# A change to a kernel

A Trainium2 kernel in Tile. Each change is traced through the code before it is run; then its result is given, and at the end why.

## The inputs

From the reference program:

~~~python
D_MODEL = 1024
BATCH = 1
SEQ = 256
DEPTH = 2
N_EVEN = (DEPTH + 1) // 2
N_ODD = DEPTH // 2
HEAD_DIM = 64
NEG = -1e30
BIG = 1e30
NORM_EPS = 1e-6
N_BUCKETS = 32
MAX_DISTANCE = 1024
N_BIAS_HEADS = 8
NSA_HEADS = 8
NSA_KV_HEADS = 2
NSA_GROUP = NSA_HEADS // NSA_KV_HEADS
CMP_LEN = 32
CMP_STRIDE = 16
CMP_HIDDEN = 256
SLC_BLOCK = 64
SLC_TOPN = 16
NSA_WINDOW = 512
NSA_QBLOCK = 128
MOBA_HEADS = 8
MOBA_BLOCK = 256
MOBA_TOPK = 3
MOBA_QBLOCK = 32
MLA_HEADS = 4
MLA_Q_RANK = 256
MLA_KV_RANK = 128
MLA_NOPE = 128
MLA_ROPE = 64
MLA_V = 128
ROPE_THETA = 10000.0
DENSE_QBLOCK = 128
SWA_HEADS = 8
SWA_KV_HEADS = 2
SWA_GROUP = SWA_HEADS // SWA_KV_HEADS
SWA_WINDOW = 128
SWA_QBLOCK = 128
N_EXPERTS = 16
N_GROUPS = 4
EXPERTS_PER_GROUP = N_EXPERTS // N_GROUPS
TOP_K = 2
D_EXPERT = 512
MOE_BLOCK = 256
ADA_INIT = 0.5
EVEN_WIDTHS = (NSA_HEADS * HEAD_DIM,) + (NSA_KV_HEADS * HEAD_DIM,) * 6 + (3 * NSA_HEADS,) + (MOBA_HEADS * HEAD_DIM,) * 3
EVEN_IN = sum(EVEN_WIDTHS)
~~~

The reference program's inputs, by name, type and shape:

~~~text
x: float32 [1, 256, 1024]
c: float32 [1, 1024]
rel_table: float32 [32, 8]
router_w: float32 [1024, 16]
router_b: float32 [16]
final_norm: float32 [1024]
norm_mix: float32 [2, 1024]
norm_ffn: float32 [2, 1024]
ada_w: float32 [2, 1024, 6144]
ada_b: float32 [2, 6144]
moe_w_gate: float32 [2, 16, 1024, 512]
moe_w_up: float32 [2, 16, 1024, 512]
moe_w_down: float32 [2, 16, 512, 1024]
ev_w_in: float32 [1, 1024, 2840]
ev_w_out: float32 [1, 1024, 1024]
nsa_pos_k: float32 [1, 32, 64]
nsa_pos_v: float32 [1, 32, 64]
nsa_ck_w1: float32 [1, 2048, 256]
nsa_ck_w2: float32 [1, 256, 64]
nsa_cv_w1: float32 [1, 2048, 256]
nsa_cv_w2: float32 [1, 256, 64]
od_w_in: float32 [1, 1024, 1216]
od_w_out: float32 [1, 1024, 1024]
mla_q_norm: float32 [1, 256]
mla_kv_norm: float32 [1, 128]
mla_w_q_up: float32 [1, 256, 768]
mla_w_kv_up: float32 [1, 128, 1024]
swa_sinks: float32 [1, 8]
~~~

## The kernel

This version passes the check below. Parts that the changes do not touch are left out, as marked.

~~~python
import math
from contextlib import ExitStack, nullcontext
import numpy as np
import concourse.bass as bass
import concourse.tile as tile
from concourse import mybir
from concourse._compat import with_exitstack
F32 = mybir.dt.float32
F32R = mybir.dt.float32r
BF16 = mybir.dt.bfloat16
I32 = mybir.dt.int32
AF = mybir.ActivationFunctionType
# ... lines 13 to 19 left out
CAP = 64
# ... lines 21 to 78 left out
    where, at = {}, 0
# ... lines 80 to 88 left out
def trunk(ctx, tc, ins, out):
    nc = tc.nc
    mm, vec, act, pool, sp = nc.tensor.matmul, nc.vector, nc.scalar, nc.gpsimd, nc.sync
    cp = ctx.enter_context(tc.tile_pool(name="cp", bufs=1))
    ring = ctx.enter_context(tc.tile_pool(name="ring", bufs=RING))
    rooms = ctx.enter_context(tc.tile_pool(name="rooms", bufs=EXTRA))
    big = ctx.enter_context(tc.tile_pool(name="big", bufs=1))
    hp = ctx.enter_context(tc.tile_pool(name="hp", bufs=2))
# ... lines 97 to 102 left out
    def bank(tag, shape, name=None):
# ... lines 104 to 110 left out
        elif len(shape) == 4:
# ... lines 112 to 121 left out
    def left(n, then, more):
        order[:] = ["wx"] * n + ["w"] * then + ["wx"] * more + ["w"] * (RING - then)
    def carve(*shapes):
        t, at, out = room(), 0, []
        for shape in shapes:
# ... lines 127 to 132 left out
            elif len(shape) == 3:
# ... lines 134 to 144 left out
        tiles = []
# ... lines 146 to 154 left out
    def load_chunks(parts, n, per, small=iter(())):
        tiles = []
        for c0 in range(0, n, per):
            t = slot(per, 2048 // per)
            parts(t, c0)
# ... lines 160 to 172 left out
    def evac(o, i, scale=None):
# ... lines 174 to 179 left out
        elif scale is None:
# ... lines 181 to 236 left out
    GATE = {}
# ... lines 238 to 261 left out
            GATE[v] = big.tile([P, D], F32, name="GATE", tag="GATE")
# ... lines 263 to 292 left out
        for i, at in enumerate(todo):
# ... lines 294 to 318 left out
    def warm(func, after):
        act.activation(w4.tile([1, 1], F32, tag="warm", name="warm", bufs=1), after[0:1, 0:1], func, scale=0.0)
# ... lines 321 to 328 left out
        line = wk.tile([P, 512], F32, tag="adac", name="line")[0:8, 0:384]
# ... lines 330 to 450 left out
    def attend(wk, jobs, between):
# ... lines 452 to 502 left out
        before = None
        stages = [(j, t) for j in jobs for t in range(2)]
        sc = scores(*stages[0])
        for i, (j, t) in enumerate(stages):
            ahead = scores(*stages[i + 1]) if i + 1 < len(stages) else None
            now = exponents(j, t, sc)
            if before is not None:
                weights(*before)
            between()
            if before is not None:
                outputs(*before)
            before, sc = now, ahead
        weights(*before)
        between()
        outputs(*before)
# ... lines 518 to 792 left out
    def moe(cp, wk, layer, norm, end):
# ... lines 794 to 875 left out
        def gather(XG, n, o):
            for k in range(8):
# ... lines 878 to 881 left out
                if k % 2:
                    act.activation(XG[:, k, :], b, AF.Identity, bias=sh[:, k:k + 1], scale=fa[:, k:k + 1])
                else:
                    vec.tensor_scalar(XG[:, k, :], b, fa[:, k:k + 1], sh[:, k:k + 1], ALU.mult, ALU.add)
# ... lines 886 to 901 left out
        def gate_up(XG, c0, parts, Wg, Wu):
            out = []
            for W, tag in ((Wg, "mm"), (Wu, "sc")):
                b = bank(tag, [P, 512])
                put = in_line()
                for k in range(8):
                    for a, at in parts:
                        put(b[at], XG[:, k, c0 + at.start:c0 + at.stop], W[a][k], start=k == 0, stop=k == 7)
# ... lines 910 to 918 left out
            tb = bank("tp", [P, 4, P])
            hk = hid.rearrange("p (k m) -> p k m", k=4)
            for k in range(4):
                nc.tensor.transpose(tb[:, k, :], hk[:, k, :], ident)
            hT = wk.tile([P, 4, P], F32, tag="hT", name="hT", bufs=1)
            act.copy(hT, tb)
            return hT
        def by_slot(o, w, n, put):
            st = bank("tp", [P, 512])
            tt = st[:, 0:256].rearrange("p (t s) -> p t s", t=2)
            for t in range(2):
                nc.tensor.transpose(tt[:, t, :], o[:, t].bitcast(F32), ident)
            for t in range(2):
                mm(st[:, 256:256 + n], o[:, t].bitcast(F32), w[:, t], start=t == 0, stop=t == 1)
            put(tt, st[:, 256:256 + n])
        def row_tiles():
            return ada_tile(), wk.tile([P, 2, 512], F32R, tag="yg", name="yg")
        def split_rows(v, yg, eng):
            act.copy(yg[:, 0, :], v)
            split_sub(eng, yg[:, 1, :], v, yg[:, 0, :])
        def combine(OT, yg, sl):
            for t in range(2):
                cb = bank("tp", [P, sl.stop - sl.start])
                for i, x in enumerate(yg):
                    mm(cb, OT[:, t, :], x, start=i == 0, stop=i == 1)
                vec.tensor_tensor(X[:, t, sl], X[:, t, sl], cb, ALU.add)
        def down(put, parts, y, hT, Wd, k, half):
            for a, at in parts:
                put(y[at], hT[:, k, at], Wd[a][k][:, 512 * half:512 * half + 512], start=k == 0, stop=k == 3)
        def rows_of(y, w, sl, parted=True):
            v, yg = row_tiles()
            n = sl.stop - sl.start
            v, yg = v[:, 0:n], yg[:, :, 0:n]
            vec.scalar_tensor_tensor(v, y, w, gate[:, sl], ALU.mult, ALU.mult)
            if not parted:
                return [v]
            split_rows(v, yg, vec)
            return [yg[:, 0], yg[:, 1]]
        def load_experts(nm, experts, k, tiles=None, queue=sp, fine=False):
            out = [[] for _ in experts]
            for h in range(2):
                for i, e in enumerate(experts):
                    t = tiles.pop(0) if tiles else slot(4, 512)
                    v = ins[nm][layer][bass.ds(e, 1)].rearrange("o (p k) f -> p (o k) f", k=k)
                    n = k // 2
                    t = t.rearrange("p a b -> p (a b)").rearrange("p (k f) -> p k f", k=n)
                    if not (fine and h):
                        queue.dma_start(t, v[:, n * h:n * h + n, :])
                    out[i].append((t, n))
            for k0 in range(0, n if fine else 0, 2):
                for x, e in zip(out, experts):
                    v = ins[nm][layer][bass.ds(e, 1)].rearrange("o (p k) f -> p (o k) f", k=k)
                    queue.dma_start(x[1][0][:, k0:k0 + 2, :], v[:, n + k0:n + k0 + 2, :])
            return [Rows(x) for x in out]
        def load_both(nm, e0):
            v = ins[nm][layer][e0:e0 + 2].rearrange("a (p k) f -> p a k f", k=8)
            tiles = []
            for k in range(0, 8, 2):
                t = slot(4, 512).rearrange("p (a k) f -> p a k f", a=2)
                sp.dma_start(t, v[:, :, k:k + 2, :])
                tiles.append(t)
            return [Rows([(t[:, a], 2) for t in tiles]) for a in range(2)]
        def pick_tile():
            return wk.tile([P, 2, 256], F32R, tag="pick", name="pick")
        def picked(groups, pos):
            o = pick_tile()
            places, at = [x for g in groups for x in GROUPS[g]], 0
            while places:
                p0, m = places[0]
                n = 1
                while n < len(places) and places[n] == (p0 + n, m):
                    n += 1
                pick(o[:, :, at:at + n * m * BLOCK], pos[:, :, p0:p0 + n], m * BLOCK)
                at += n * m * BLOCK
                places = places[n:]
            return o, at
        def gathered(o, n):
            XG = hp.tile([P, 8, n], F32, tag="HT", name="XG")
            gather(XG, n, o)
            return o, XG
# ... lines 999 to 1005 stand in the diff
                first = sum(len(g) for g in GROUPS[:i])
                self.owner = const("owner")[:, first:first + self.n]
                es = list(range(self.p0, self.p0 + self.n))
                if i:
                    es = [load_value(ex_p[:, e:e + 1], [(ET.SP, ET.Pool)[self.after]], NE - 1) for e in es]
                self.es = es
                self.Wd = None
            def hidden(self):
                names = ("moe_w_gate", "moe_w_up")
                if self.first:
                    W = [load_both(nm, self.p0) for nm in names]
                else:
                    W = [load_experts(nm, self.es, 8, queue=(sp, pool)[self.after], fine=self.last and nm == names[1])
                         for nm in names]
                self.hid = gate_up(self.XG, self.c0, self.parts, *W)
            def slots(self):
                self.OT = wk.tile([P, 2, P], F32R, tag="OT", name="OT")
                self.w = wk.tile([P, 1], F32, tag="w", name="w")
                def put(tt, wb):
                    act.copy(self.OT, tt)
                    junk = wk.tile([P, 3], F32, tag="wj", name="wj")[:, 0:self.n]
                    vec.tensor_tensor_reduce(out=junk, in0=wb, in1=self.owner, scale=1.0, scalar=0.0, op0=ALU.mult,
                                             op1=ALU.add, accum_out=self.w)
                by_slot(self.o[:, :, self.c0:self.c0 + 128], placed[:, 2:4, self.p0:self.p0 + self.n], self.n, put)
            def turn(self):
                self.hT = transposed(self.hid)
            def load_down(self):
                if self.Wd is not None:
                    return
                if not self.last:
                    self.Wd = load_experts("moe_w_down", self.es, 4, queue=(sp, pool)[self.after])
                    return
                src = [ins["moe_w_down"][layer][bass.ds(e, 1)].rearrange("o (p k) f -> p (o k) f", k=4) for e in self.es]
                self.Wd = []
                for sl, step in zip(end.pieces, (2, 4, 2)):
                    n = sl.stop - sl.start
                    if n == 512:
                        tiles = [slot(4, n) for _ in range(2)]
                    else:
                        tile_ = slot(8, n)
                        tiles = [tile_[:, 0:4], tile_[:, 4:8]]
                    for k in range(0, 4, step):
                        for t, v in zip(tiles, src):
                            sp.dma_start(t[:, k:k + step], v[:, k:k + step, sl])
                    self.Wd.append(tiles)
            def rows(self):
                self.load_down()
                halves = [slice(0, 512), slice(512, 1024)]
                y = [bank("o", [P, 512]) for _ in range(2)]
                put = in_line()
                for k in range(4):
                    for h in range(2):
                        down(put, self.parts, y[h], self.hT, self.Wd, k, h)
                rows = [rows_of(y[h], self.w, halves[h]) for h in range(2)]
                late.extend([lambda h=h: combine(self.OT, rows[h], halves[h]) for h in range(2)])
            def finish(self):
                end.start()
                self.load_down()
                ahead = None
                for i, sl in enumerate(end.pieces):
                    y = bank("o", [P, sl.stop - sl.start])
                    put = in_line()
                    for k in range(4):
                        for a, at in self.parts:
                            put(y[at], self.hT[:, k, at], self.Wd[i][a][:, k, :], start=k == 0, stop=k == 3)
                    rows = rows_of(y, self.w, sl, i < 2)
                    if ahead is not None:
                        ahead()
                    if i < 2:
                        def ahead(i=i, sl=sl, rows=rows):
                            combine(self.OT, rows, sl)
                            end.piece(i, XH[1])
                end.store(self.OT, rows[0])
        NR = 7
        w_x = cp.tile([P, 1], F32, name="w_x")
        OT_x = cp.tile([P, 2, 2, P], F32R, name="OT_x")
        sides = [slice(0, 64), slice(64, 128)]
        def x_hidden(XG, W):
            hid = XG.rearrange("p k s -> p (k s)")[:, 0:256]
            g, u = bank("mm", [P, 256]), bank("sc", [P, 256])
            for w, b in zip(W, (g, u)):
                for k in range(8):
                    for h, at in enumerate(sides):
                        mm(b[at], XG[:, k, :], w[k][:, 256 * h:256 * h + 256], start=k == 0, stop=k == 7)
# ... lines 1090 to 1098 left out
        def x_transposed(XG, hid):
            hT = XG[:, 4:8, :]
# ... lines 1101 to 1122 left out
        placed = cp.tile([P, 6, 16], F32, name="placed")
        def places():
# ... lines 1125 to 1132 left out
            vec.scalar_tensor_tensor(key, route[:, 4, 0:n], 16.0, ids[:, 0:n], ALU.mult, ALU.add)
            wide = [P, n, n]
            more, here = (x[:, 0:n * n].rearrange("p (a b) -> p a b", b=n) for x in (ada_tile(), ada_tile()))
            vec.tensor_tensor(more, key.unsqueeze(1).to_broadcast(wide), key.unsqueeze(2).to_broadcast(wide), ALU.is_gt)
            rank = cp.tile([P, n], F32, name="rank")
            vec.tensor_reduce(rank, more, AX.X, ALU.add)
            vec.tensor_tensor(here, rank.unsqueeze(1).to_broadcast(wide), const("ranks").unsqueeze(2).to_broadcast(wide),
                              ALU.is_equal)
            for i in (5, 4, 0, 1, 2, 3):
                vec.tensor_tensor(more, route[:, i, 0:n].unsqueeze(1).to_broadcast(wide), here, ALU.mult)
                vec.tensor_reduce(placed[:, i, 0:n], more, AX.X, ALU.add)
                if i == 5:
                    vec.tensor_copy(ex_p[:, 0:n], placed[0:1, 5, 0:n])
            vec.tensor_copy(placed[:, :, n:16], route[:, :, n:16])
        at_x = cp.tile([P, 2, NR], F32, name="at_x")
        wt_x = cp.tile([P, 2, NR], F32, name="wt_x")
        ex_x = cp.tile([1, NR + 1], I32, name="ex_x")
        def rounds():
            pos, Wt, cnt, ids = placed[:, 0:2], placed[:, 2:4], placed[:, 4], placed[:, 5]
            over = cp.tile([P, 16], F32, name="over")
            vec.tensor_tensor(over, cnt, const("size"), ALU.subtract)
            need = cp.tile([P, 16], F32, name="need")
            vec.tensor_scalar(need, over, 0.0, None, ALU.is_gt)
            for r in (1, 2):
                vec.scalar_tensor_tensor(need, over, float(r * CAP), need, ALU.is_gt, ALU.add)
            upto = need
            for i in range(4):
                d = 1 << i
                nxt = cp.tile([P, 16], F32, name=f"upto{i}")
                vec.tensor_copy(nxt[:, 0:d], upto[:, 0:d])
                vec.tensor_tensor(nxt[:, d:16], upto[:, d:16], upto[:, 0:16 - d], ALU.add)
                upto = nxt
            before = cp.tile([P, 16], F32, name="before")
            vec.tensor_tensor(before, upto, need, ALU.subtract)
            number = cp.tile([P, NR], F32, name="number")
            vec.tensor_scalar(number, const("iota")[:, 0:NR], -1000.0, None, ALU.add)
            wide = lambda x: x.unsqueeze(1).to_broadcast([P, NR, 16])
            rn = number.unsqueeze(2).to_broadcast([P, NR, 16])
            here, tmp = (cp.tile([P, NR, 16], F32, tag=n, name=n) for n in ("here", "here_t"))
            vec.tensor_tensor(here, wide(before), rn, ALU.is_le)
            vec.tensor_tensor(tmp, wide(upto), rn, ALU.is_gt)
            vec.tensor_tensor(here, here, tmp, ALU.mult)
            def of(o, x):
                vec.tensor_tensor(tmp, here, wide(x), ALU.mult)
                vec.tensor_reduce(o, tmp, AX.X, ALU.add)
            skip, ex = (cp.tile([P, NR], F32, name=n) for n in ("skip", "ex"))
            of(ex, ids)
            vec.tensor_copy(ex_x[:, 0:NR], ex[0:1])
            vec.tensor_copy(ex_x[:, NR:NR + 1], upto[0:1, 15:16])
            vec.tensor_tensor(over, cnt, over, ALU.subtract)
            vec.scalar_tensor_tensor(over, before, -float(CAP), over, ALU.mult, ALU.add)
            of(skip, over)
            vec.scalar_tensor_tensor(skip, number, float(CAP), skip, ALU.mult, ALU.add)
            for t in range(2):
                of(wt_x[:, t], Wt[:, t])
                of(at_x[:, t], pos[:, t])
            vec.tensor_tensor(at_x, at_x, skip.unsqueeze(1).to_broadcast([P, 2, NR]), ALU.subtract)
        def round_(i, space, o, XG):
            e = load_value(ex_x[:, i:i + 1], [ET.SP], NE - 1)
            tiles = list(space)
            W = [load_experts(nm, [e], 8, tiles)[0] for nm in ("moe_w_gate", "moe_w_up")]
            Wd, = load_experts("moe_w_down", [e], 4, tiles)
            pick(o, at_x[:, :, i:i + 1].to_broadcast([P, 2, 2]), CAP)
            gather(XG, CAP, o)
            hid = x_hidden(XG, W)
            x_slots(o, wt_x[:, :, i:i + 1])
            for f in x_down(x_transposed(XG, hid), Wd):
                f()
        def rest():
            space = [slot(4, 512) for _ in range(6)]
            o = pick_tile()[:, :, 0:2 * CAP]
            XG = hp.tile([P, 8, CAP], F32, tag="HT", name="XG")
            n = load_value(ex_x[:, NR:NR + 1], [ET.PE, ET.Activation, ET.DVE, ET.SP], NR)
            def go(i):
                if i < NR:
                    with tc.If(n >= i + 1):
                        round_(i, space, o, XG)
                        go(i + 1)
            go(0)
        o, XG = gathered(*picked([0], route[:, 0:2]))
# ... lines 1213 to 1222 stand in the diff
            if p.last:
                end.load()
            p.hidden()
            if before is not None:
# ... lines 1227 to 1236 stand in the diff
            before = p
        flush()
        warm(AF.Sqrt, before.hid)
        if layer:
            before.finish()
        else:
            before.rows()
            flush()
    class Final:
        pieces = [slice(0, 512), slice(512, 768), slice(768, 1024)]
        def load(self):
            self.FN = hp.tile([P, D], F32, name="FN", tag="HT")
            act.dma_start(self.FN, ins["final_norm"].unsqueeze(0).to_broadcast([P, D]))
        def start(self):
            self.banks = [bank(tag, [P, 256]) for tag in ("mm", "sc")]
            for t, b in enumerate(self.banks):
                mm(b, ident, X[:, t, self.pieces[2]], start=True, stop=False, skip_group_check=True)
        def piece(self, i, junk):
            sl = self.pieces[i]
            if i == 0:
                self.ss = w4.tile([P, 2, 2], F32, tag="ssx", name="ssx")
                self.XO = big.tile([P, 2, D], F32, name="XO", tag="XN")
            for t in range(2):
                act.activation(junk[:, t, sl], X[:, t, sl], AF.Square, accum_out=self.ss[:, t, i:i + 1])
            for t in range(2):
                pool.tensor_tensor(self.XO[:, t, sl], X[:, t, sl], self.FN[:, sl], ALU.mult)
            if i == 1:
                self.ms = w4.tile([P, 2], F32, tag="rsx", name="ms")
                vec.tensor_tensor(self.ms, self.ss[:, :, 0], self.ss[:, :, 1], ALU.add)
                vec.tensor_scalar(self.ms, self.ms, 1.0 / D, EPS, ALU.mult, ALU.add)
        def store(self, OT, v):
            sl = self.pieces[2]
            r = w4.tile([P, 2], F32, tag="rsx", name="rsx")
            for t, b in enumerate(self.banks):
                mm(b, OT[:, t, :].bitcast(F32), v, start=False, stop=True, skip_group_check=True)
            for t, b in enumerate(self.banks):
                act.activation(X[:, t, sl], b, AF.Square, accum_out=r[:, t:t + 1])
                act.activation(r[:, t:t + 1], r[:, t:t + 1], AF.Sqrt, scale=1.0 / D, bias=self.ms[:, t:t + 1])
            for t in range(2):
                vec.reciprocal(r[:, t:t + 1], r[:, t:t + 1])
            for t, b in enumerate(self.banks):
                o, x, rt = out[0, t * P:(t + 1) * P, :], self.XO[:, t, :], r[:, t:t + 1]
                act.activation(x[:, 0:512], x[:, 0:512], AF.Copy, scale=rt)
                vec.scalar_tensor_tensor(x[:, sl], b, rt, self.FN[:, sl], ALU.mult, ALU.mult)
                vec.tensor_scalar(x[:, 512:768], x[:, 512:768], rt, None, ALU.mult)
                sp.dma_start(o[:, 512:1024], x[:, 512:1024])
                (sp, act)[t].dma_start(o[:, 0:512], x[:, 0:512])
    def odd_mixer(big, wk, OT, banks, CT, CM):
        cp = big
        w_in = ins["od_w_in"][0]
        QN_, KN = carve((4, S), (4, S))
        VM, QR, KR = carve((2, 4, P), (2, S), (1, 2, S))
        QA, KS, VS = carve((4, S), (1, 2, S), (1, 2, P))
        W0 = load_k8(w_in[:, 0:384], w_in[:, 1088:1216])
        W2 = load_k8(w_in[:, 960:1088], w_in[:, 384:448])
        Wqu = slot(2, 768)
        sp.dma_start(Wqu, ins["mla_w_q_up"][0].rearrange("(k p) f -> p k f", p=P))
        Wku = slot(1, 1024)
        sp.dma_start(Wku, ins["mla_w_kv_up"][0].rearrange("(k p) f -> p k f", p=P))
        W1 = load_k8(w_in[:, 448:960])
        HH = modulated(1, banks)
        QN = cp.tile([P, 3], F32, name="QN")
        qr = cp.tile([3, P], F32, name="qr")
        act.dma_start(qr[0:2], ins["mla_q_norm"].rearrange("o (k p) -> (o k) p", p=P))
        act.dma_start(qr[2:3], ins["mla_kv_norm"])
        b = bank("sc", [P, 3])
        nc.tensor.transpose(b, qr, ident[:3, :3])
        vec.tensor_copy(QN, b)
        BMR, BM = bias_rows(big)
        block_diag(KR)
        block_diag(KS)
        def put_c(t, b):
            evac(VS[:, 0, t, :], b[:, 384:512])
            cl = wk.tile([P, 384], F32, tag="cl", name="cl")
            r = rstd(b[:, 0:256], 256, cl[:, 0:256])
            vec.tensor_scalar(cl[:, 0:256], b[:, 0:256], r, None, ALU.mult)
            r = rstd(b[:, 256:384], 128, cl[:, 256:384])
            vec.tensor_scalar(cl[:, 256:384], b[:, 256:384], r, None, ALU.mult)
            tb = bank("tp", [P, 3, P])
            for k in range(3):
# ... lines 1317 to 1351 left out
        for i in range(2):
            b = bank("o", [P, S])
            for k in range(2):
                for a in range(2):
                    c0 = 192 * (2 * i + a) + 128
                    mm(b[64 * a:64 * a + 64], Wqu[:, k, c0:c0 + 64], CT[:, k, :], start=k == 0, stop=k == 1)
# ... lines 1358 to 1435 left out
        return big.tile([P, 8, S], F32, name="OT", tag="XN")
# ... lines 1437 to 1492 left out
~~~

## The check

Each version is built for the chip and then run in the instruction-level simulator with its race detector on. The run must end, and the outputs must be finite and agree with the reference within bounds. A version can fail by a data race, a semaphore race, a deadlock, NaN or inf, wrong values, a read of memory that it has not written, or a refusal by the build. The simulator fills memory that was never written with NaN and refuses most reads of bytes that still belong to an earlier tile. Tile gives a tile its slot at its first write; tiles of one tag take their slots in the order in which the code first writes them, while other ready work may be reordered; a deadlock over slots is found when the kernel is built.

## Change 1, to the kernel above

~~~diff
--- before.py
+++ after.py
@@ -999,7 +999,7 @@
         class Group:
             def __init__(self, i, o, XG, c0):
                 self.first, self.last = i == 0, (layer, i) == (1, len(GROUPS) - 1)
-                self.after = i == 4
+                self.after = i == 3
                 self.o, self.XG, self.c0 = o, XG, c0
                 self.p0, self.n = GROUPS[i][0][0], len(GROUPS[i])
                 self.parts = blocks(GROUPS[i])
@@ -1213,10 +1213,11 @@
         places()
         for h in range(2):
             vec.tensor_scalar(OT_x[:, h], ident.unsqueeze(1).to_broadcast([P, 2, P]), 0.0, None, ALU.mult)
-        before, c0 = None, 0
+        then = picked([1, 2], placed[:, 0:2])
+        before = None
         for i in range(len(GROUPS)):
-            p = Group(i, o, XG, c0)
-            if i == 4:
+            p = Group(i, o, XG, 128 * (i > 0 and i % 2 == 0))
+            if i == 3:
                 before.load_down()
                 flush()
                 rest()
@@ -1227,10 +1228,10 @@
                 before.rows()
             p.slots()
             p.turn()
-            c0 = 128 - c0 if i else 0
             if i % 2 == 0 and i < 5:
-                o, XG = gathered(*picked([i + 1, i + 2], placed[:, 0:2]))
-                c0 = 0
+                o, XG = gathered(*then)
+            elif i < 5:
+                then = picked([i + 2, i + 3], placed[:, 0:2])
             if i == 0:
                 rounds()
             flush()
~~~

### Trace

1. The hunks in order.
   - Hunk 1: `self.after = i == 3`. It picks the group whose expert registers load on Pool and whose gate, up and down weights go out on `pool` instead of `sp`.
   - Hunk 2a: `then = picked([1, 2], placed[:, 0:2])` before the loop. It touches tag "pick", `[P, 2, 256]` F32R.
   - Hunk 2b: the offset argument becomes `128 * (i > 0 and i % 2 == 0)`. It indexes columns of `XG` and `self.o`.
   - Hunk 2c: `rest()` runs at `i == 3`. It touches six ring slots, one "pick" tile, one "HT" tile and registers on PE, Activation, DVE and SP.
   - Hunk 3: the running `c0` goes. `gathered(*then)` runs at even `i < 5`, and `picked([i + 2, i + 3], ...)` at odd `i < 5`.

2. Does the offset keep its values? The last gather covers groups 5 and 6, so the loop has seven trips.
   - Old: trip 0 has 0, and a gather resets to 0 for trip 1. `128 - c0` gives 128 at trip 2. The sequence runs 0, 0, 128, 0, 128, 0, 128.
   - New: `i > 0` is False at 0, giving 0. Trips 1 to 6 give 0, 128, 0, 128, 0, 128.
   - The values are the same, and the product of 128 and a bool is a legal slice bound.

3. Does each trip get the right selection?
   - Trip 0 gathers the pre-loop [1, 2], used by trips 1 and 2.
   - Trip 1 picks [3, 4]; trip 2 gathers them for 3 and 4.
   - Trip 3 picks [5, 6]; trip 4 gathers them for 5 and 6.
   - Trip 5 fails `i < 5` in both branches.
   - The rebinding of `o, XG` still happens only at even trips, after `p.slots()`, so group 3 and group 4 share the [3, 4] pair.

4. Is `placed` written before the earlier pick? `places()` stands directly above in the context lines. It fills `placed[:, i, 0:n]` for all six rows and then the tail with `vec.tensor_copy(placed[:, :, n:16], route[:, :, n:16])`. The pick reads rows 0 and 1 afterwards, and Tile draws the dependency.

5. Are there enough "pick" slots? The `wk` pool's count is not printed. It can be bounded from the old code: at trip 4 `rest()` wrote its own pick tile while group 4 still needed the [3, 4] tile in `p.slots()`. Hence at least two slots exist. With two:
   - P0 ([0]) takes a slot, and P1 ([1, 2]) the other before the loop. Group 0 reads P0 in `slots()` of trip 0, which frees it.
   - P2 ([3, 4]) at trip 1 takes P0's slot. P1 is still live for `slots()` of trips 1 and 2.
   - R (in `rest`) at trip 3 takes P1's slot, whose last reader was group 2's `slots()` in trip 2.
   - P3 ([5, 6]) at the end of trip 3: P2 is live until group 4's `slots()`, and R is finished.

6. The sharp point is P3. Would it demand P2's slot and wait for a reader that comes later? Strict rotation would give P3 the slot of P2, and group 4's `by_slot(self.o...` would follow the blocked write. The allocator, however, takes slots from a free pool, with a release that depends on all accessors of the tile. R's accessors are `pick`, `gather` and `x_slots` inside `rest()`, all earlier in code than P3 and none depending on P3. R's slot is therefore free, and P3 goes there. At most two pick tiles are live at any point.

7. The "HT" tag has `bufs=2` in `hp`. At trip 2's end XG(3,4) takes the slot of XG(0), whose reader `gate_up` is past; XG(1,2) has had its last `hidden` in trip 2. At trip 3 `rest()` takes XG(1,2)'s slot. At trip 4's end XG(5,6) comes after group 4's `hidden`, with `rest`'s tile done. `FN` in the last trip of layer 1 finds a slot free. Two are live at most, so no wait is circular.

8. Does `rest()` at trip 3 find its inputs? `ex_x`, `at_x` and `wt_x` are written in `rounds()`, called at `i == 0`. `load_value(ex_x[:, NR:NR + 1]` follows two trips later. `OT_x` is zeroed before the loop. Each round adds its own overflow rows into `X`, and the additions commute with the groups' up to rounding. In layer 1, `finish` still comes after all of it, so `end.start()` reads an `X` that already holds the rounds' rows.

9. Ring slots around `rest()`. At trip 3, `before` is group 2: `before.load_down()` fixes its `Wd` before the six slots of `space`, and the later call in `rows()` returns at `if self.Wd is not None`. Group 2's weights were not on Pool, so they go out on `sp`. Then come group 3's gate and up tiles. Could these wait for ever? The six tiles of `space` are read only inside `rest()`, and `Wd` of group 2 is read in `before.rows()`. Both need nothing allocated after group 3's hidden weights. The exact tag order from `slot` and the member counts of `GROUPS` are left out; no printed line makes the shifted order hold more at once.

10. Pool queue. Why does the group after `rest()` use it? `n` is loaded on PE, Activation, DVE and SP only, so Pool stays outside the `If`. Hunk 1 moves the flag together with `rest()`, so the match persists. `self.es` uses `[ET.SP, ET.Pool][self.after]`, and both `load_experts` calls use `(sp, pool)[self.after]`, so register and issuing engine agree for group 3 (Pool) and group 4 (now SP). The DMAs are plain F32 copies with no cast shown; a DMA issued from GpSimd is a software-generated one on the same 16 engines, as the Trainium skill's DMA page says. Their completion is carried by Tile's semaphores.

11. Does group 3's late `load_down` on Pool cross group 4's SP loads harmfully? At trip 4, `hidden` of group 4 writes its tiles on SP, then `rows()` of group 3 writes four or so on Pool. Group 4's matmuls need only its own tiles, and group 3's hidden tiles are already consumed. The old trip 5 had this shape with groups 4 and 5. No cycle appears.

12. Leftover names: `c0` is no longer read in the loop, `then` is bound before trip 0 uses it, and `before = None` remains. No operand changes engine or memory, and no space grows.

13. Weighing. Data, offsets and order of definition all hold. The riskiest access is P3's write at trip 3 while P2 is live; it closes because `rest()`'s pick tile is released before it and slots come from a free pool. The unseen ring order leaves some doubt of a deadlock. The forecast is that the version passes.

Verdict before the run: it passes the check (chance of passing: 80 in 100).

### Result

The version passed the check. It also gave the right result on a Trainium2 chip.

## Why change 1 passed

A near version deadlocked:

~~~text
DeadlockException: Deadlock detected!
Tile GATE_4733 (needed by I-4734, InstDMACopy from kernel.py::263) is waiting for a slot of tag 'GATE' (without tag= or offset=, a tile's tag is its name) of pool 'big' (bufs=1); all of that tag's slots are held by GATE_2293.
Tile pick_3168 (needed by I-3176, BassTileConditionalBlock from kernel.py::1208) is waiting for a slot of tag 'pick' (without tag= or offset=, a tile's tag is its name) of pool 'm0w' (bufs=2); all of that tag's slots are held by pick_2735, pick_3126.
If the tiles on a line above must be live at the same time, raise bufs= for their tag or give some of them another tag.
  line 1490, in kernel: with tile.TileContext(nc) as tc:
~~~

From that version to this one:

~~~diff
--- before.py
+++ after.py
@@ -1000,5 +1000,5 @@
             def __init__(self, i, o, XG, c0):
                 self.first, self.last = i == 0, (layer, i) == (1, len(GROUPS) - 1)
-                self.after = i == 4
+                self.after = i == 3
                 self.o, self.XG, self.c0 = o, XG, c0
                 self.p0, self.n = GROUPS[i][0][0], len(GROUPS[i])
@@ -1218,5 +1218,5 @@
         for i in range(len(GROUPS)):
             p = Group(i, o, XG, 128 * (i > 0 and i % 2 == 0))
-            if i == 4:
+            if i == 3:
                 before.load_down()
                 flush()
~~~

The rule, from the build's message: tag 'pick' in pool 'm0w' has `bufs=2`, so a third pick tile waits until one of two is released.

The change forms each selection after [0] a trip before its gather. Trip 1 makes [3, 4]; the end of trip 3 makes [5, 6]. The [3, 4] tile is read until `p.slots()` of trip 4, through `by_slot(self.o[:, :, self.c0:self.c0 + 128]`. From the end of trip 3 to that read, both slots are taken.

`rest()` needs its own, `o = pick_tile()[:, :, 0:2 * CAP]`. With `if i == 3:` it runs when only [3, 4] is live: [1, 2] had its last read in `p.slots()` of trip 2, and [5, 6] is not yet written. The tile of `rest()` is released after its rounds, and [5, 6] can follow.

The near version kept `if i == 4:`. There `rest()` came with [3, 4] and [5, 6] both live, and their remaining readers, from `p.slots()` and `gathered(*then)` of trip 4 on, stand after it. The message says this: pick_3168, needed by a `BassTileConditionalBlock`, waits while pick_2735 and pick_3126 hold the slots. These are likely [3, 4] and [5, 6]. The GATE line is likely a consequence, since `rows_of` still has to read `gate`.

In the earlier kernel [5, 6] was picked only after `p.slots()` of trip 4.

The trace in hindsight. Steps 5 and 6 decided it: two slots, [3, 4] plus the tile of `rest()` at trip 3, then [5, 6] in the freed slot. The message confirms the inferred count for 'm0w'. Neither step notes that `rest()` at trip 4 would now meet two live tiles, which is why it had to move.

Step 8 is false in a detail: "follows two trips later". `rounds()` runs in trip 0 and `rest()` in trip 3, three trips later; the order holds. Step 12 is false where it says that no operand changes engine: as step 10 itself says, the weight loads and expert registers of group 3 move to Pool and those of group 4 to SP.

Steps 9 and 11 rest on left-out lines, the order in `slot` and the members of `GROUPS`; "four or so" is a guess. The pass settles the doubt about the ring for the build.

To carry over. When a tile's first write moves a trip earlier, count the live tiles of its tag at every other place that takes one, such as a conditional block, and compare with `bufs`. Where the live tiles fill `bufs`, a block that takes a slot must not stand before the readers that free one, unless those readers can be reordered ahead of it.
